# A change to a kernel

A Trainium2 kernel in raw Bass. Each change is traced through the code before it is run; then its result is given, and at the end why.

## The inputs

From the reference program:

~~~python
D_MODEL = 1024
BATCH = 1
SEQ = 256
DEPTH = 2
HEAD_DIM = 64
ROPE_THETA = 500000.0
ROPE_FRAC = 4
EPS = 1e-6
Q_BLOCK = 128
A_WIDTH = D_MODEL // 2
A_GROUPS = 4
A_GDIM = A_WIDTH // A_GROUPS
A_CHUNK = 128
B_HEADS = 8
B_QK_DIM = 32
B_V_DIM = 2 * B_QK_DIM
B_WIDTH = B_HEADS * B_V_DIM
C_WIDTH = D_MODEL // 2
C_KERNEL = 31
D_HEADS = 8
D_KV_GROUPS = 2
D_WIDTH = D_HEADS * HEAD_DIM
CMP_BLOCK = 32
CMP_STRIDE = 16
CMP_HIDDEN = 2 * HEAD_DIM
SLC_BLOCK = 64
SLC_TOPK = 16
WINDOW = 512
MEM_TOKENS = 256
M_HEADS = 4
M_WIDTH = M_HEADS * HEAD_DIM
MIX_WIDTH = A_WIDTH + B_WIDTH + M_WIDTH
EVEN_SPLITS = (A_WIDTH, A_WIDTH, A_WIDTH,
               2 * B_HEADS * B_QK_DIM, 2 * B_HEADS * B_QK_DIM, B_WIDTH, B_WIDTH,
               M_WIDTH, M_WIDTH)
ODD_SPLITS = (C_WIDTH, C_WIDTH, C_WIDTH,
              D_WIDTH, 6 * D_KV_GROUPS * HEAD_DIM, 3 * D_HEADS, D_WIDTH,
              M_WIDTH, M_WIDTH)
EVEN_IN = sum(EVEN_SPLITS)
ODD_IN = sum(ODD_SPLITS)
DEPTH_2 = 1
def setup_inputs(seed=0):
    out = dict(first_inputs(seed))
    for name, value in second_inputs(seed + 1).items():
        if name != "x":
            out[name + "_2"] = value
    return out
def setup_inputs(seed=0):
    import zlib
    import numpy as np
    out = dict(_drawn_inputs(seed))
    spreads = {}
    factors = {'mem_norm': 8.0,
     'l0_a_vnorm': 5.371,
     'l0_b_qnorm': 3.176,
     'l0_b_knorm': 3.023,
     'l0_b_lk1': 3.407,
     'l0_b_lq2': 200.0,
     'l0_b_subln': 3.843,
     'l0_m_qnorm': 8.0,
     'l0_m_knorm': 8.0,
     'l1_c_conv_b': 4.896,
     'l1_c_norm': 3.642,
     'l1_d_qnorm': 8.0,
     'l1_d_knorm': 8.0,
     'l1_d_cmp_pos_k': 21.539,
     'l1_d_cmp_pos_v': 31.072,
     'l1_m_qnorm': 8.0,
     'l1_m_knorm': 8.0,
     'norm1_w_2': 4.024,
     'merge_gate_b_2': 8.0,
     'ret_gn_w_2': 21.809,
     'lru_conv_b_2': 20.762,
     'lru_b_r_2': 49.715,
     'lru_b_i_2': 41.483,
     'norm2_w_2': 13.13,
     'ffn_conv_b_2': 19.313,
     'norm_f_w_2': 22.813}
    for name, (base, spread) in spreads.items():
        noise = np.random.default_rng([zlib.crc32(name.encode()), seed]).standard_normal(out[name].shape)
        drawn = base * np.exp(spread * noise) if base else spread * noise
        out[name] = __import__('jax').numpy.asarray(drawn.astype(out[name].dtype))
    for name, factor in factors.items():
        out[name] = (out[name] * factor).astype(out[name].dtype)
    return out
~~~

## The kernel

This version passes the check below. Parts that the changes do not touch are left out, as marked.

~~~python
from contextlib import ExitStack
import numpy as np
import concourse.bass as bass
from concourse import mybir
F32 = mybir.dt.float32
F32R = mybir.dt.float32r
I32 = mybir.dt.int32
ALU = mybir.AluOpType
ACT = mybir.ActivationFunctionType
AX_X = mybir.AxisListType.X
P = 128
S = 256
T = S // P
D = 1024
KT = D // P
CH = 512
HC = CH // 2
HALF = KT * HC
# ... lines 19 to 30 left out
N_CMP = 15
RET_HEADS = 4
FFN_STEPS = 6
EARLY = [("ident", P), ("causal", 3 * P), ("tril_t", P), ("cos0", 2 * 4), ("sin0", 2 * 4),
         ("mem_norm", KT), ("l0_norm", KT), ("a_vnorm", 512), ("a_bs", 4), ("a_ws_t", 512),
         ("b_qnorm", 32), ("b_knorm", 32), ("b_lq1", 32), ("b_lk1", 32), ("b_lq2", 32), ("b_lk2", 32),
         ("b_subln", 64), ("m0_qnorm", 64), ("m0_knorm", 64), ("m1_qnorm", 64), ("m1_knorm", 64),
         ("l1_norm", KT), ("cos1", 2 * 8), ("sin1", 2 * 8), ("cos_cmp", 8), ("sin_cmp", 8),
         ("cmp_mask", 2 * 16), ("cmp_valid", 2), ("conv_w", 4 * 31), ("conv_b", 4), ("c_norm", 512),
         ("d_qnorm", 64), ("d_knorm", 64), ("cmp_pos", 32), ("cmp_w2", 128), ("inv_freq", 64)]
LATE = [("norm1", KT), ("decay", RET_HEADS * 3 * P), ("ret_gn", KT), ("merge_b", 2 * KT), ("lru_conv_w", KT * 4),
        ("lru_conv_b", KT), ("lru_b_r", KT), ("lru_b_i", KT), ("lru_lambda", KT), ("norm2", KT),
# ... lines 43 to 52 left out
def out_halves(layer):
    return [(f"out{layer}_r", 0)] + [(f"out{layer}", c) for c in range(4)]
def both(names):
    return [(n, h) for n in names for h in range(2)]
HALVES = (both(["kv0", "kv1", "b_q", "b_k", "m_qg0", "b_v"] + L0_FILL) + out_halves(0)
# ... lines 58 to 63 left out
class Ring:
    def __init__(self, full, free, names):
        self.full, self.free, self.names = full, free, names
        self.index = {n: i for i, n in enumerate(names)}
        self.after = {}
# ... lines 69 to 86 left out
        self.sem, self.names, self.done = sem, names, 0
# ... lines 88 to 92 left out
    def wait(self, eng, name):
        eng.wait_ge(self.sem, self.names.index(name) + 1)
class Chain:
    def __init__(self, eng, sem):
        self.eng, self.sem, self.count = eng, sem, 0
# ... lines 98 to 101 left out
class Unit:
# ... lines 103 to 114 left out
    def seg(self, t):
        return slice(self.keys[0] * t, self.keys[0] * t + self.keys[t])
    def cols(self, t, kb):
        at = self.keys[0] * t + P * kb
        return slice(at, at + min(P, self.keys[t]))
UNITS0 = [Unit("mem", h) for h in range(4)] + [Unit("diff", h, m) for h in range(8) for m in range(2)]
UNITS1 = [Unit("mem", h) for h in range(4)] + [Unit(k, h) for h in range(8) for k in ("cmp", "slc", "win")]
FILL_MM = 4 * T * KT
def fill_after(i, n):
    return min(FILL_MM, FILL_MM * (i + 1) // n)
def pieces_at(i, n):
    before = fill_after(i - 1, n) // KT if i else 0
    return range(before, fill_after(i, n) // KT)
def xpose_names():
# ... lines 129 to 131 left out
    out += ["z0", "z1", "ym0", "ya0_0", "ya0_1", "yb0_0", "yb0_1"]
    out += [f"x1_{j}" for j in range(4)] + ["cmp", "dq0", "dq1", "hid_k", "hid_v", "dk0", "dk1", "hid_t", "kvc", "kc", "mq1"]
    out += [("unit", len(UNITS0) + i) for i in range(len(UNITS1))]
    out += ["yc0", "yc1", "ym1", "yb1_0", "yb1_1", "ya1_0", "ya1_1"]
# ... lines 136 to 138 left out
def proj_names():
    out = []
    for b in ["kv0", "kv1", "b_q", "b_k", "m_qg0", "b_v"] + L0_FILL + ["out0"] + \
            ["d_q", "dkv1", "dkv2", "m_qg1"] + L1_FILL + ["out1"] + \
# ... lines 143 to 150 left out
def build(nc, early_d, late_d, positions_d, x_d, mem_d, blocks_d, out_d):
    e_at, e_width = offsets(EARLY)
    l_at, l_width = offsets(LATE)
    half_index = {h: i for i, h in enumerate(HALVES)}
    half_done = {}
    with ExitStack() as ctx:
        def sb(name, shape, dt=F32):
            return ctx.enter_context(nc.sbuf_tensor(name, shape, dt))
        def sem(name):
            return ctx.enter_context(nc.semaphore(name))
        x = sb("x", [P, T, D])
        h_rows = sb("h_rows", [P, T, D])
        rows = sb("rows", [P, T, 4096])
        h_t = (sb("h_hi", [P, KT, S], F32R), sb("h_lo", [P, KT, S], F32R))
        y_t = (sb("y_hi", [P, KT, S], F32R), sb("y_lo", [P, KT, S], F32R))
# ... lines 166 to 177 left out
        half_bias = sb("half_bias", [P, 4 * KT])
        decay_coef = sb("decay_coef", [P, 2, KT])
        lam_exp_in = sb("lam_exp_in", [P, KT])
# ... lines 181 to 211 left out
        psum = ctx.enter_context(nc.psum_tensor("psum", [P, 8, 512], F32))
        PROJ_BANK, SCORE_BANK, XPOSE_BANK, OUT_BANK = 0, 2, 4, 6
# ... lines 214 to 219 left out
        def tile_of(c0, f):
            return rows[:, f // 4, c0 + S * (f % 4):c0 + S * (f % 4 + 1)]
        def pair_of(c0, i):
            return rows[:, i // 2, c0 + 512 * (i % 2):c0 + 512 * (i % 2 + 1)]
# ... lines 224 to 229 left out
        SRC = ([f"{n}{j}" for n in ("mem", "x0_") for j in range(4)] + ["ym0", "ya0_0", "ya0_1", "yb0_0", "yb0_1"]
               + [f"x1_{j}" for j in range(4)] + ["cmp", "ym1", "yb1_0", "yb1_1", "ya1_0", "ya1_1"]
# ... lines 232 to 238 left out
        proj = Ring([sem(f"proj_full{i}") for i in range(2)], [sem(f"proj_free{i}") for i in range(2)], proj_names())
        xpose = Ring([sem(f"xpose_full{i}") for i in range(2)], [sem(f"xpose_free{i}") for i in range(2)],
                     xpose_names())
        n_units = len(UNITS0) + len(UNITS1)
        score = Ring([sem(f"score_full{i}") for i in range(2)], [sem(f"score_free{i}") for i in range(2)],
                     list(range(len(UNITS0))) + [("out0", 2), ("out0", 3)] + list(range(len(UNITS0), n_units))
                     + [("out1", 2), ("out1", 3)] + list(range(n_units, n_units + RET_HEADS)))
# ... lines 246 to 250 left out
        normed = Milestones(sem("normed"), ["mem", "x0", "mk0", "mk1", "q", "k", "mq0", "a_v", "y_m0", "y_a0", "y_b",
                                               "x1", "dq", "dk", "hid", "kc", "mq1", "conv", "y_m1",
                                               "y_d", "y_c", "x2", "rq", "rk", "g_ret", "x3"])
        NORMS = [("mem", 2), ("x0", 2), ("mk0", 8), ("mk1", 8), ("q", 32), ("k", 32), ("mq0", 8), ("a_v", 8),
                 ("y_b", 16), ("x1", 2), ("dq", 16), ("dk", 8), ("kc", 2), ("mq1", 8), ("y_c", 2), ("x2", 2), ("gn0", 4), ("gn1", 4),
                 ("x3", 2), ("final", 2)]
        mean_ready = Milestones(sem("mean_ready"), [n for n, _ in NORMS])
        rstd_ready = Milestones(sem("rstd_ready"), [n for n, _ in NORMS])
        squares = Milestones(sem("squares"), ["mem", "x0", "x1", "x2", "x3", "final"])
        lam_dots = sem("lam_dots")
        lam_exp = sem("lam_exp")
        gate_m = Milestones(sem("gate_m"), [0, 1])
        fill_act = Milestones(sem("fill_act"), [(0, k, p) for p in range(8) for k in (("square", "tanh") if p < 4 else ("tanh",))] +
# ... lines 264 to 269 stand in the diff
        yc_tanh = sem("yc_tanh")
        yc_normed = sem("yc_normed")
        sin_args, sin_ready = sem("sin_args"), sem("sin_ready")
        lru_coef = sem("lru_coef")
        lam_neg, lam_neg_exp = sem("lam_neg"), sem("lam_neg_exp")
        lru_in = sem("lru_in")
        lru_exp = sem("lru_exp")
        lru_ratio, lru_root = sem("lru_ratio"), sem("lru_root")
        y_lru_ready = sem("y_lru_ready")
        ret_sums = sem("ret_sums")
        ret_decayed = sem("ret_decayed")
        g_tanh = sem("g_tanh")
        mix_tanh = sem("mix_tanh")
# ... lines 283 to 288 left out
        def wait_half(eng, half):
            eng.wait_ge(w_lo_ready, 2 * (half_index[half] + 1))
        def split_part(w, q):
            return w[:, q // 2 % SPLIT_SLOTS, q % 2 * QUARTER:(q % 2 + 1) * QUARTER]
        def half_view(half, cols=HC):
            i = half_index[half] % SPLIT_SLOTS
# ... lines 295 to 297 left out
        def turned(eng, *names):
            for name in names:
                xpose.read(eng, name)
# ... lines 301 to 324 left out
        def _(pe):
            begun = [0]
            def begin(half):
                assert half_index[half] == begun[0]
                begun[0] += 1
                wait_half(pe, half)
            def ends(half, sem_, value):
                half_done[half_index[half]] = (sem_, value)
            def fill(ring, mm, name):
                ring.filled(mm, name)
                ring.after[name] = begun[0]
            def full_value(ring, name):
                return ring.full[ring.slot(name)], ring.index[name] // len(ring.full) + 1
            def products(out, lhs, rhs, start, stop, shared_bank=False):
                nc.tensor.matmul(out, lhs[0], rhs[0], start=start, stop=False, skip_group_check=shared_bank)
                nc.tensor.matmul(out, lhs[0], rhs[1], start=False, stop=False, skip_group_check=shared_bank)
                return nc.tensor.matmul(out, lhs[1], rhs[0], start=False, stop=stop, skip_group_check=shared_bank)
            def pick(pair, *at):
                return [part[at] for part in pair]
            def rows_piece(name, half, src, cols=HC):
                proj.claim(pe, (name, half))
                begin((name, half))
                w = half_view((name, half))
                for t in range(T):
                    for k in range(KT):
                        mm = products(psum[:, PROJ_BANK + proj.slot((name, half)), t * HC:t * HC + cols],
                                      pick(src, slice(None), k, slice(t * P, (t + 1) * P)),
                                      pick(w, slice(None), k, slice(0, cols)), k == 0, k == KT - 1)
                        if t == T - 1 and k == KT - 1:
                            fill(proj, mm, (name, half))
                            ends((name, half), *full_value(proj, (name, half)))
                        if k % 2 == 1:
                            yield
            def features_piece(name, half, src):
                proj.claim(pe, (name, half))
                begin((name, half))
                w = half_view((name, half))
                for a in range(2):
                    for k in range(KT):
                        mm = products(psum[:, PROJ_BANK + proj.slot((name, half)), a * S:(a + 1) * S],
                                      pick(w, slice(None), k, slice(a * P, (a + 1) * P)),
                                      pick(src, slice(None), k, slice(None)), k == 0, k == KT - 1)
                        if a == 1 and k == KT - 1:
                            fill(proj, mm, (name, half))
                            ends((name, half), *full_value(proj, (name, half)))
# ... lines 370 to 375 left out
            def turn_pair(name, tiles):
                xpose.claim(pe, name)
                bank = psum[:, XPOSE_BANK + xpose.slot(name), :]
                for j in range(2):
                    for t in range(T):
                        at = j * S + t * P
                        mm = nc.tensor.transpose(bank[:, at:at + P], tiles(j, t), ident)
                fill(xpose, mm, name)
            def out_rest(layer):
                half = (f"out{layer}_r", 0)
                begin(half)
                w = half_view(half, D)
                turned(pe, f"ym{layer}")
                for c in range(4):
                    ring, bank = out_ring(c)
                    use = (f"out{layer}", c)
                    ring.claim(pe, use)
                    for t in range(T):
                        for k in range(2):
                            mm = products(psum[:, bank + ring.slot(use), t * HC:(t + 1) * HC],
# ... lines 396 to 415 stand in the diff
                    mm = nc.tensor.matmul(psum[:, SCORE_BANK + score.slot(i), u.seg(t)],
                                          q[:, t * P:(t + 1) * P], k[:, 0:u.keys[t]], start=True, stop=True)
                fill(score, mm, i)
            def unit_turn(i, u):
                pe.wait_ge(probs_ready, i + 1)
                xpose.claim(pe, ("unit", i))
                bank = psum[:, XPOSE_BANK + xpose.slot(("unit", i)), :]
                for n, (t, kb) in enumerate(u.blocks):
                    rows_ = u.cols(t, kb).stop - u.cols(t, kb).start
                    mm = nc.tensor.transpose(bank[0:rows_, n * P:(n + 1) * P], logits[:, i % 3, u.cols(t, kb)], ident)
                fill(xpose, mm, ("unit", i))
            def unit_values(i, u, v, col, first, last):
                xpose.read(pe, ("unit", i))
                for n, (t, kb) in enumerate(u.blocks):
                    ends = n + 1 == len(u.blocks) or u.blocks[n + 1][0] != t
                    mm = nc.tensor.matmul(psum[:, OUT_BANK + t, col:col + 64],
                                          probs_t[0:v(kb).shape[0], i % 2, n * P:(n + 1) * P],
                                          v(kb), start=(first and kb == 0), stop=(last and ends),
                                          skip_group_check=True)
                mm.then_inc(pv_done, 1)
# ... lines 436 to 438 left out
            for j in range(4):
                turn_pair(f"mem{j}", lambda a, t: rows[:, t, (2 * j + a) * P:(2 * j + a + 1) * P])
            turned(pe, "mem2", "mem3")
            project("kv0", y_t)
            normed.wait(pe, "x0")
            for j in range(4):
                turn_pair(f"x0_{j}", lambda a, t: h_rows[:, t, (2 * j + a) * P:(2 * j + a + 1) * P])
            project("kv1", y_t)
            turned(pe, "x0_2", "x0_3")
            project("b_q", h_t)
            for l in range(2):
                normed.wait(pe, f"mk{l}")
                turn_pair(f"mk{l}", lambda a, t: mkv[:, l, t, a * P:(a + 1) * P])
            project("b_k", h_t)
            normed.wait(pe, "q")
            for j in range(2):
                turn_pair(f"q{j}", lambda a, t: rows[:, t, 1536 + (2 * j + a) * P:1536 + (2 * j + a + 1) * P])
            project("m_qg0", h_t)
            normed.wait(pe, "k")
            for j in range(2):
                turn_pair(f"k{j}", lambda a, t: rows[:, t, 2048 + (2 * j + a) * P:2048 + (2 * j + a + 1) * P])
            project("b_v", h_t)
            normed.wait(pe, "mq0")
            turn_pair("mq0", lambda a, t: rows[:, t, 3584 + a * P:3584 + (a + 1) * P])
            turned(pe, "k0", "k1", "mq0")
            turned(pe, "q0", "q1", "mk0", "mk1")
# ... lines 465 to 475 left out
            def layer_units(units, base, operands, fill, group_starts):
                filler = (s for name in fill for t in range(T)
                          for s in (features_piece if name in ("c_a", "c_b") else rows_piece)(name, t, h_t))
# ... lines 479 to 491 left out
                        unit_values(base + i - 2, units[i - 2], *operands(units[i - 2])[2:])
                for _ in filler:
                    pass
            layer_units(UNITS0, 0, operands0, L0_FILL, {4: "mem0"})
            pe.wait_ge(ws_ready, 1)
            normed.wait(pe, "a_v")
            for t in range(T):
                xpose.claim(pe, f"z{t}")
                for g in range(4):
                    mm = nc.tensor.matmul(psum[:, XPOSE_BANK + xpose.slot(f"z{t}"), g * P:(g + 1) * P],
                                          ws_masked[:, g * P:(g + 1) * P], rows[:, t, 512 + g * P:512 + (g + 1) * P],
                                          start=True, stop=True)
# ... lines 504 to 518 stand in the diff
            turned(pe, "x1_2", "x1_3")
            project("d_q", h_t)
            project("dkv1", h_t)
            chunk_read(pe, "dkv1")
            turn_pair("cmp", lambda a, t: rows[:, t, 512 + a * P:512 + (a + 1) * P])
            normed.wait(pe, "dq")
            for j in range(2):
                turn_pair(f"dq{j}", lambda a, t: rows[:, t, (2 * j + a) * P:(2 * j + a + 1) * P])
            project("dkv2", h_t, (HC, 24))
            src_lo.wait(pe, "cmp")
            for half in range(2):
                begin(("cmp_w1", half))
                w1 = half_view(("cmp_w1", half), P)
                for r, name in ((0, "hid_k"), (64, "hid_v")):
                    if half == 0:
                        xpose.claim(pe, name)
                    for j in range(16):
                        mm = products(psum[0:2 * N_CMP, XPOSE_BANK + xpose.slot(name), 0:P],
                                      [part[r:r + 64, half, :, :, j].rearrange("p g n -> p (g n)") for part in cmp_parts],
                                      pick(w1, slice(r, r + 64), j), (half, j) == (0, 0), (half, j) == (1, 15))
                    if half == 1:
                        fill(xpose, mm, name)
                        for h in range(2):
                            ends(("cmp_w1", h), *full_value(xpose, name))
            normed.wait(pe, "dk")
            for j in range(2):
                turn_pair(f"dk{j}", lambda a, t: rows[:, t, 3072 + (2 * j + a) * P:3072 + (2 * j + a + 1) * P])
            project("m_qg1", h_t)
            normed.wait(pe, "hid")
            xpose.claim(pe, "hid_t")
            for c in range(2):
                mm = nc.tensor.transpose(psum[:, XPOSE_BANK + xpose.slot("hid_t"), c * 2 * N_CMP:(c + 1) * 2 * N_CMP],
                                         hid_rows[:, c, :], ident[0:2 * N_CMP, 0:2 * N_CMP])
            fill(xpose, mm, "hid_t")
            turned(pe, "hid_t")
            xpose.claim(pe, "kvc")
            for c in range(2):
                for g in range(2):
                    at = (2 * c + g) * 64
                    mm = nc.tensor.matmul(psum[0:N_CMP, XPOSE_BANK + xpose.slot("kvc"), at:at + 64],
                                          hid[:, c, g * N_CMP:(g + 1) * N_CMP], E("cmp_w2")[:, c * 64:(c + 1) * 64],
                                          start=True, stop=True)
            fill(xpose, mm, "kvc")
            normed.wait(pe, "kc")
            xpose.claim(pe, "kc")
            for g in range(2):
                mm = nc.tensor.transpose(psum[:, XPOSE_BANK + xpose.slot("kc"), g * 16:(g + 1) * 16],
                                         kc_rows[0:16, g].rearrange("p a d -> p (a d)"), ident[0:16, 0:16])
            fill(xpose, mm, "kc")
            normed.wait(pe, "mq1")
            turn_pair("mq1", lambda a, t: rows[:, t, 1536 + a * P:1536 + (a + 1) * P])
            turned(pe, "dq0", "dq1", "dk0", "dk1", "kc", "mq1")
# ... lines 571 to 577 left out
                    k, v = kc_t[r:r + 64, g, :], lambda kb: kvc[0:16, 1, g, :]
                else:
                    j = 2 * (u.kind == "win") + g
                    k, v = k_t[r:r + 64, j, :], lambda kb: rows[:, kb, 1024 + 64 * j:1024 + 64 * (j + 1)]
                return q_t[r:r + 64, u.head // 2, :], k, v, 64 * u.head, u.kind == "cmp", u.kind == "win"
            layer_units(UNITS1, len(UNITS0), operands1, L1_FILL, {0: "diff", 4: "mem1"})
            normed.wait(pe, "conv")
            for t in range(T):
                xpose.claim(pe, f"yc{t}")
                for f in range(4):
                    mm = nc.tensor.transpose(psum[:, XPOSE_BANK + xpose.slot(f"yc{t}"), f * P:(f + 1) * P],
                                             conv_out[:, f, t * P:(t + 1) * P], ident)
# ... lines 590 to 604 stand in the diff
            turned(pe, "x2_2", "x2_3")
            def project_features(name, src):
                for half in range(2):
                    for _ in features_piece(name, half, src):
                        pass
            project_features("x_lru0", h_t)
            project_features("x_lru1", h_t)
            project("r_q", h_t)
            project("r_k", h_t)
            project_features("y_lru0", h_t)
            project_features("y_lru1", h_t)
            for c, name in enumerate(("rq", "rk")):
                normed.wait(pe, name)
                for j in range(2):
                    turn_pair(f"{name}{j}", lambda a, t: rows[:, t, c * 512 + (2 * j + a) * P:c * 512 + (2 * j + a + 1) * P])
            src_lo.wait(pe, "xc")
            begin(("lru_w", 0))
            begin(("lru_w", 1))
            lru_w = [[part.rearrange("p (b k) j -> p b k j", b=4) for part in half_view(("lru_w", c))] for c in range(2)]
            for b in range(4):
                for c, name in enumerate("ri"):
# ... lines 626 to 628 left out
                    for j in range(2):
                        for k in range(2):
                            mm = products(bank[:, j * S:(j + 1) * S],
                                          pick(lru_w[c], slice(None), b, k, slice(j * P, (j + 1) * P)),
                                          pick(y_t, slice(None), 2 * b + k, slice(None)), k == 0, k == 1)
                    fill(proj, mm, use)
                    proj.after[use] -= 1
                    ends(("lru_w", c), *full_value(proj, use))
            project("r_v0", h_t)
            project("r_v1", h_t)
            turned(pe, "rq0", "rq1", "rk0", "rk1")
            chunk_read(pe, "r_v0")
            chunk_read(pe, "r_v1")
            def retention_scores(h):
# ... lines 643 to 646 left out
                fill(score, nc.tensor.matmul(bank[:, S:S + P], k_t[:, h, P:S], q_t[:, h, P:S], start=True, stop=True), i)
            def retention_values(h):
# ... lines 649 to 655 left out
                fill(xpose, nc.tensor.matmul(bank[:, S:2 * S], s_t[:, 2 * P:3 * P], v[1], start=False, stop=True),
# ... lines 657 to 662 left out
            project("g_ret0", h_t)
            project("g_ret1", h_t)
            for name in MIX_ORDER[0:4]:
                project_features(name, h_t)
            normed.wait(pe, "g_ret")
            for j in range(4):
                turn_pair(f"ret_y{j}", lambda a, t: h_rows[:, t, (2 * j + a) * P:(2 * j + a + 1) * P])
# ... lines 670 to 672 left out
            turned(pe, "ret_y2", "ret_y3")
            project_features("ret_o0", h_t)
            project_features("ret_o1", h_t)
# ... lines 676 to 679 left out
            for j in range(4):
                turn_pair(f"x3_{j}", lambda a, t: h_rows[:, t, (2 * j + a) * P:(2 * j + a + 1) * P])
            turned(pe, "x3_2", "x3_3")
            def ffn_down(i):
                for h in range(2):
                    src_lo.wait(pe, f"ffn{2 * i + h}")
                    begin((f"down{i}", h))
                    w = half_view((f"down{i}", h), D)
                    for k in range(2):
                        for t in range(T):
                            for half in range(2):
                                mm = products(psum[:, 4 + 2 * t + half, :],
                                              pick(y_t, slice(None), 4 * (i % 2) + 2 * h + k, slice(t * P, (t + 1) * P)),
                                              pick(w, slice(None), k, slice(half * CH, (half + 1) * CH)),
                                              (i, h, k) == (0, 0, 0), (i, h, k) == (FFN_STEPS - 1, 1, 1))
                    mm.then_inc(down_done, 1)
                    ends((f"down{i}", h), down_done, 2 * i + h + 1)
            for i in range(FFN_STEPS):
                project_features(f"up_g{i}", h_t)
                project_features(f"up_v{i}", h_t)
# ... lines 700 to 703 left out
        def _(act):
            link = Chain(act, act_chain)
            split = [0]
            def split_to(n):
                while split[0] < min(n, len(HALVES)):
                    j = split[0]
                    if j >= SPLIT_SLOTS:
                        act.wait_ge(*half_done[j - SPLIT_SLOTS])
                    for q in (2 * j, 2 * j + 1):
                        act.wait_ge(quarter_landed[q % RAW_SLOTS], 16 * (q // RAW_SLOTS + 1))
                        nc.scalar.activation(split_part(w_hi, q), raw[:, q % RAW_SLOTS, :],
                                             ACT.Copy).then_inc(w_hi_ready, 1)
                    split[0] += 1
            def arrive(ring, name):
                split_to(ring.after[name] + LEAD)
                ring.arrived(act, name)
            def settle(ring, name):
                split_to(ring.after[name] + LEAD)
                ring.read(act, name)
# ... lines 723 to 747 left out
            def copy_chunk(name, dst, cols=(HC, HC)):
                for half in range(2):
                    arrive(proj, (name, half))
                    c = slice(half * HC, half * HC + cols[half])
# ... lines 752 to 754 left out
            def unit_exp(i, u):
                split_to(score.after[i] + LEAD - 1)
# ... lines 757 to 762 left out
                split_to(score.after[i] + LEAD)
                act.wait_ge(exp_done, i + 1)
            def unit_evac(i, u):
                arrive(xpose, ("unit", i))
                if i >= 2:
                    split_to(pv_after[i - 2] + LEAD)
# ... lines 769 to 779 left out
            split_to(LEAD)
            sources_hi("mem", y_t, E("mem_norm"))
            copy_chunk("kv0", mkv[:, 0])
            sources_hi("x0_", h_t, E("l0_norm"))
# ... lines 784 to 796 left out
            def fill_half(layer, p, name, gelu):
                arrive(proj, name)
                if layer == 1 and p < 2:
# ... lines 800 to 802 left out
                if layer == 1 and p < 4:
                    return
                if p >= 2:
                    settle(proj, (([L0_FILL, L1_FILL][layer])[(p - 2) // 2], p % 2))
                src = bank_of(name)
                if gelu:
                    fill_act.mark(nc.scalar.activation(act_tmp[:, p % 2, :], src, ACT.Square), (layer, "square", p), act)
                else:
                    fill_act.mark(nc.scalar.activation(act_tmp[:, p % 2, :], src, ACT.Tanh, scale=0.5),
                                  (layer, "tanh", p), act)
            def fill_tanh(layer, p):
                fill_poly.wait(act, (layer, p))
                fill_act.mark(nc.scalar.activation(act_tmp[:, p % 2, :], act_tmp[:, p % 2, :], ACT.Tanh, scale=GELU_C),
                              (layer, "tanh", p), act)
            def layer_units(layer, units, base, fill, groups):
                n = len(units)
                for i in range(n + 2):
                    if i < n:
                        unit_exp(base + i, units[i])
                        for p in pieces_at(i, n):
                            gelu = layer == 0 and p < 4
                            fill_half(layer, p, (fill[p // 2], p % 2), gelu)
                            if gelu:
                                fill_tanh(layer, p)
                    if 1 <= i <= n:
                        unit_evac(base + i - 1, units[i - 1])
                    for last, name, dst, width in groups:
                        if i == last + 2:
                            split_to(pv_after[base + last] + LEAD)
                            act.wait_ge(pv_done, base + last + 1)
                            for t in range(T):
                                ins = nc.scalar.activation(dst(t), psum[:, OUT_BANK + t, 0:width], ACT.Copy)
                            heads_out.mark(ins, name, act)
            layer_units(0, UNITS0, 0, L0_FILL,
                        [(3, "mem0", lambda t: rows[:, t, 3584:3840], 256),
                         (19, "diff", lambda t: rows[:, t, 1536:2048], 512)])
# ... lines 839 to 844 stand in the diff
            x_ready.wait(act, "x1")
            square_sums("x1", x)
            sources_hi("x1_", h_t, E("l1_norm"))
            copy_chunk("d_q", rows[:, :, 0:512])
            copy_chunk("dkv1", rows[:, :, 512:1024])
            upper("cmp", cmp_parts[0], cmp_blocks)
            copy_chunk("dkv2", rows[:, :, 1024:1304], (HC, 24))
            nc.scalar.activation(gates[:, :, :], rows[:, :, 1280:1304], ACT.Tanh, scale=0.5).then_inc(gates_tanh, 1)
            act.wait_ge(gates_tanh, 1)
            for j, name in enumerate("kv"):
                arrive(xpose, f"hid_{name}")
                hid_tanh.mark(nc.scalar.activation(act_tmp[0:2 * N_CMP, j, 0:P],
                                                   psum[0:2 * N_CMP, XPOSE_BANK + xpose.slot(f"hid_{name}"), 0:P],
                                                   ACT.Tanh, scale=0.5), name, act)
            copy_chunk("m_qg1", rows[:, :, 1536:2048])
            gate_m.mark(nc.scalar.activation(gate_tmp[:, :, :], rows[:, :, 1792:2048], ACT.Tanh, scale=0.5), 1, act)
            layer_units(1, UNITS1, len(UNITS0), L1_FILL,
                        [(3, "mem1", lambda t: rows[:, t, 1536:1792], 256),
                         (27, "nsa", lambda t: rows[:, t, 3072:3584], 512)])
# ... lines 864 to 869 stand in the diff
            act.dma_start(late, late_d).then_inc(loaded["late"], 16)
            for j in range(2):
                source_hi(f"ya1_{j}", y_t[0][:, 2 * j:2 * j + 2, :], 0.25)
            split_to(score.after[("out1", 3)] + LEAD)
            x_ready.wait(act, "x2")
            square_sums("x2", x)
            act.wait_ge(loaded["late"], 16)
            sources_hi("x2_", h_t, L("norm1"))
            def copy_features(name, c0, i0, func=ACT.Copy):
                for half in range(2):
                    arrive(proj, (name, half))
                    proj.freed(nc.scalar.activation(pair_of(c0, i0 + half),
# ... lines 882 to 894 left out
            for b in range(4):
                for c, name in enumerate("ri"):
# ... lines 897 to 900 left out
                    for j in range(2):
                        f = 2 * b + j
                        dst = tile_of(3072, f) if name == "r" else act_tmp[:, b % 2, j * S:(j + 1) * S]
                        ins = nc.scalar.activation(dst, psum[:, PROJ_BANK + proj.slot(use), j * S:(j + 1) * S],
                                                   ACT.Tanh, scale=0.5, bias=half_bias[:, c * KT + f:c * KT + f + 1])
# ... lines 906 to 937 left out
            for name in MIX_ORDER[0:4]:
# ... lines 939 to 941 left out
                for half in range(2):
                    use = (name, half)
                    arrive(proj, use)
                    for a in range(2):
                        f = 4 * b + 2 * half + a
                        ins = nc.scalar.activation(
                            tile_of((1024, 2048)[c], f), bank_of(use)[:, a * S:(a + 1) * S], ACT.Tanh,
                            scale=0.5, bias=half_bias[:, (2 + c) * KT + f:(2 + c) * KT + f + 1])
                    proj.freed(ins, use, act)
            for j in range(4):
                source_hi(f"ret_y{j}", h_t[0][:, 2 * j:2 * j + 2, :], L("ret_gn")[:, 2 * j:2 * j + 2])
            for i in range(4):
                split_to(proj.after[(f"ret_o{i // 2}", i % 2)] + LEAD)
                upper(f"mix{i}", y_t[0][:, 2 * i:2 * i + 2, :].rearrange("p k s -> p (k s)"), pair_of(1024, i))
            split_to(proj.after[("mix_out1", 1)] + LEAD)
            x_ready.wait(act, "x3")
            square_sums("x3", x)
            sources_hi("x3_", h_t, L("norm2"))
            for i in range(FFN_STEPS):
                for half in range(2):
                    split_to(proj.after[(f"up_g{i}", half)] + LEAD)
# ... lines 963 to 966 left out
                for half in range(2):
                    split_to(proj.after[(f"up_v{i}", half)] + LEAD)
# ... lines 969 to 971 left out
            split_to(len(HALVES))
# ... lines 973 to 975 left out
        def _(vec):
# ... lines 977 to 979 left out
            def split_to(n):
                split[0] = max(split[0], min(n, len(HALVES)))
            def arrive(ring, name):
                split_to(ring.after[name] + LEAD)
                ring.arrived(vec, name)
            def settle(ring, name):
                split_to(ring.after[name] + LEAD)
                ring.read(vec, name)
# ... lines 988 to 994 left out
            def source_lo(name, pair, k, gain):
                arrive(xpose, name)
                src_hi.wait(vec, name)
                bank = psum[:, XPOSE_BANK + xpose.slot(name), :]
                for a in range(2):
                    g = gain if isinstance(gain, float) else gain[:, a:a + 1]
                    ins = V.scalar_tensor_tensor(pair[1][:, k + a, :], bank[:, a * S:(a + 1) * S], g,
                                                 pair[0][:, k + a, :].bitcast(F32), ALU.mult, ALU.subtract)
                xpose.freed(ins, name, vec)
            def sources_lo(names, pair, gain):
                for j in range(4):
                    source_lo(f"{names}{j}", pair, 2 * j, gain[:, 2 * j:2 * j + 2])
# ... lines 1007 to 1045 left out
            def heads(base, c0, g, d):
                return base[:, :, c0:c0 + g * d].rearrange("p t (g d) -> p t g d", d=d)
# ... lines 1048 to 1066 left out
            sources_lo("x0_", h_t, E("l0_norm"))
# ... lines 1068 to 1103 left out
            for j, (name, c0, gain, dst) in enumerate((("q", 1536, "b_qnorm", q_t), ("k", 2048, "b_knorm", k_t))):
                chunk_settled("b_" + name)
                v = heads(rows, c0, 16, 32)
# ... lines 1107 to 1148 left out
            def fill_piece(layer, p, name, dst, gelu):
                src = by_tokens(bank_of(name))
                tmp = by_tokens(act_tmp[:, p % 2, :])
                if gelu:
                    fill_act.wait(vec, (layer, "square", p))
                    link(V.tensor_scalar(tmp, tmp, GELU_A, 1.0, ALU.mult, ALU.add))
                    fill_poly.mark(V.tensor_tensor(tmp, tmp, src, ALU.mult), (layer, p), vec)
                fill_act.wait(vec, (layer, "tanh", p))
                proj.freed(V.scalar_tensor_tensor(dst, tmp, 1.0, src, ALU.add, ALU.mult), name, vec)
            def layer_units(layer, units, base, fill, factor, piece, extra):
# ... lines 1159 to 1181 left out
            split_to(pv_after[len(UNITS0) - 1] + LEAD)
# ... lines 1183 to 1185 left out
            for t in range(T):
                arrive(xpose, f"z{t}")
                for g in range(4):
                    c = slice(g * P, (g + 1) * P)
                    ins = V.scalar_tensor_tensor(rows[:, t, c], psum[:, XPOSE_BANK + xpose.slot(f"z{t}"), c],
                                                 E("a_bs")[:, g:g + 1], rows[:, t, c], ALU.add, ALU.mult)
                xpose.freed(ins, f"z{t}", vec)
            for t in range(T):
                settle(xpose, f"z{t}")
            normed.mark(V.memset(lam_tmp[:, 7:8], 0.0), "y_a0", vec)
            source_lo("ym0", h_t, 0, 0.5)
            for j in range(2):
# ... lines 1198 to 1203 stand in the diff
            for j in range(2):
                source_lo(f"yb0_{j}", y_t, 4 + 2 * j, 0.5 * (1.0 - LAM_INIT))
            def residual(layer):
                for c in range(4):
                    ring, bank = out_ring(c)
                    use = (f"out{layer}", c)
                    arrive(ring, use)
                    part = x[:, :, c * HC:(c + 1) * HC]
                    ring.freed(V.tensor_tensor(part, by_tokens(psum[:, bank + ring.slot(use), :]), part, ALU.add),
                               use, vec)
            residual(0)
            x_ready.mark(V.memset(lam_tmp[:, 7:8], 0.0), "x1", vec)
# ... lines 1216 to 1218 left out
            sources_lo("x1_", h_t, E("l1_norm"))
# ... lines 1220 to 1243 left out
            lower("cmp", cmp_parts, slice(None), cmp_blocks)
# ... lines 1245 to 1313 left out
            layer_units(1, UNITS1, len(UNITS0), L1_FILL,
                        lambda u: None if u.kind == "mem" else
                        gates[:, :, 3 * u.head + ("cmp", "slc", "win").index(u.kind)], piece1, extra1)
            for _ in conv:
                pass
            vec.wait_ge(conv_sums, 1)
            for f in range(4):
                ins = V.tensor_scalar(conv_out[:, f, :], conv_out[:, f, :], 0.5, E("conv_b")[:, f:f + 1],
                                      ALU.mult, ALU.add)
            normed.mark(ins, "conv", vec)
            for t in range(T):
                arrive(xpose, f"yc{t}")
                xpose.freed(V.tensor_copy(rows[:, t, 3584:4096], psum[:, XPOSE_BANK + xpose.slot(f"yc{t}"), :]),
# ... lines 1327 to 1340 stand in the diff
            link(V.scalar_tensor_tensor(rows[:, :, 3584:4096], act_tmp[:, :, :], 1.0, rows[:, :, 3584:4096],
                                        ALU.add, ALU.mult))
            normed.mark(V.tensor_tensor(rows[:, :, 3584:4096], rows[:, :, 3584:4096], rows[:, :, 2048:2560], ALU.mult),
                        "y_c", vec)
            for j in range(2):
                source_lo(f"ya1_{j}", y_t, 2 * j, 0.25)
            residual(1)
            x_ready.mark(V.memset(lam_tmp[:, 7:8], 0.0), "x2", vec)
            vec.wait_ge(loaded["late"], 16)
            norm_rows("x2", x, h_rows)
            sources_lo("x2_", h_t, L("norm1"))
            for n, name in enumerate(("lru_b_r", "lru_b_i")):
                link(V.tensor_scalar(half_bias[:, n * KT:(n + 1) * KT], L(name), 0.5, None, ALU.mult))
            link(V.tensor_scalar(half_bias[:, 2 * KT:], L("merge_b"), 0.5, None, ALU.mult))
            link(V.tensor_scalar(L("ret_gn"), L("ret_gn"), 0.5, None, ALU.mult))
            y, z, z2, acc = (scratch[:, n * KT:(n + 1) * KT] for n in range(4))
            link(V.tensor_scalar(y, L("lru_lambda"), -1.0, None, ALU.mult))
            link(V.tensor_tensor(scratch[:, 4 * KT:5 * KT], y, L("lru_lambda"), ALU.min))
            link(V.tensor_scalar(scratch[:, 5 * KT:6 * KT], y, 0.0, None, ALU.max))
            V.tensor_copy(lam_exp_in[:, :], scratch[:, 4 * KT:5 * KT]).then_inc(lam_neg, 1)
# ... lines 1361 to 1372 left out
            link(V.scalar_tensor_tensor(acc, acc, 2.0, scratch[:, 5 * KT:6 * KT], ALU.mult, ALU.add))
# ... lines 1374 to 1379 left out
            every = (slice(None),) * 3
# ... lines 1381 to 1403 left out
            for b in range(4):
                split_to(proj.after[("lru_i", b)] + LEAD)
# ... lines 1406 to 1420 left out
            for f in range(KT):
                ins = V.tensor_tensor(tile_of(3072, f), tile_of(3072, f), xc(f), ALU.mult)
            link(ins)
            for f in range(KT):
                ins = V.tensor_tensor_scan(xc(f), tile_of(0, f), tile_of(3072, f), 0.0, ALU.mult, ALU.add)
            link(ins)
            for f in range(KT):
# ... lines 1428 to 1461 left out
            sources_lo("ret_y", h_t, L("ret_gn"))
            for name, c0 in (("lru_o", 2048), ("ret_o", 1024)):
                for b in range(2):
                    for half in range(2):
# ... lines 1466 to 1468 left out
                        part = pair_of(c0, i)
                        proj.freed(V.scalar_tensor_tensor(part, part, 1.0, bank_of(use), ALU.add, ALU.mult), use, vec)
                        if name == "ret_o":
                            src_full.mark(V.tensor_tensor(part, part, pair_of(2048, i), ALU.add), f"mix{i}", vec)
                            src_hi.wait(vec, f"mix{i}")
                            at = (slice(None), slice(2 * i, 2 * i + 2), slice(None))
# ... lines 1475 to 1484 left out
            sources_lo("x3_", h_t, L("norm2"))
            for i in range(FFN_STEPS):
# ... lines 1487 to 1505 left out
                for half in range(2):
# ... lines 1507 to 1517 left out
                    lower(name, y_t, (slice(None), slice(k, k + 2), slice(None)),
                          hidden.rearrange("p (k s) -> p k s", k=2))
            split_to(len(HALVES))
# ... lines 1521 to 1532 left out
        def _(pool):
            link = Chain(pool, pool_chain)
            split = [0]
            def split_to(n):
                while split[0] < min(n, len(HALVES)):
                    j = split[0]
                    for q in (2 * j, 2 * j + 1):
                        pool.wait_ge(w_hi_ready, q + 1)
                        nc.gpsimd.tensor_tensor(split_part(w_lo, q), raw[:, q % RAW_SLOTS, :],
                                                split_part(w_hi, q).bitcast(F32), ALU.subtract).then_inc(w_lo_ready, 1)
                    split[0] += 1
# ... lines 1544 to 1555 left out
            for n, (name, width) in enumerate(NORMS):
                if name == "y_c":
                    conv = conv_steps()
                    pool.wait_ge(loaded["early"], 16)
                    for half in range(2):
                        split_to(proj.after[("c_a", half)] + LEAD)
                        proj.read(pool, ("c_a", half))
                    for i in range(CONV_FROM, len(UNITS1)):
                        split_to(score.after[len(UNITS0) + i] + LEAD)
# ... lines 1565 to 1568 left out
                split_to(norm_level[name])
# ... lines 1570 to 1572 left out
def layout(inputs):
# ... lines 1574 to 1588 left out
    ends = 16 * np.arange(N_CMP) + 31
    cosc, sinc = rope_tables(ends, 8, 500000.0)
    padded = lambda a: np.concatenate([a, np.zeros((P - len(a), a.shape[1]), np.float32)])
    cmp_far = np.full((S, 16), FAR, np.float32)
    cmp_far[:, :N_CMP] = np.where(ends[None, :] <= pos[:, None], 0, FAR)
# ... lines 1594 to 1684 left out
~~~

## The check

Each version is built for the chip and then run in the instruction-level simulator with its race detector on. The run must end, and the outputs must be finite and agree with the reference within bounds. A version can fail by a data race, a semaphore race, a deadlock, NaN or inf, wrong values, a read of memory that it has not written, or a refusal by the build. The simulator fills memory that was never written with NaN and refuses most reads of bytes that still belong to an earlier tile.

## Change 1, to the kernel above

~~~diff
--- before.py
+++ after.py
@@ -264,6 +264,7 @@
                               [(1, "tanh", p) for p in range(4, 8)])
         fill_poly = Milestones(sem("fill_poly"), [(0, p) for p in range(4)])
         ws_ready = sem("ws_ready")
+        rest_done = sem("rest_done")
         x_ready = Milestones(sem("x_ready"), ["x1", "x2", "x3", "final"])
         gates_tanh = sem("gates_tanh")
         hid_tanh = Milestones(sem("hid_tanh"), ["k", "v"])
@@ -396,20 +397,33 @@
                                           pick(h_t, slice(None), k, slice(t * P, (t + 1) * P)),
                                           pick(w, slice(None), k, slice(c * HC, (c + 1) * HC)),
                                           k == 0 and t == 0, False, shared_bank=True)
-                ends(half, *full_value(proj, (f"out{layer}", 0)))
-            def out_project(layer):
-                for c in range(4):
+                mm.then_inc(rest_done, 1)
+                ends(half, rest_done, layer + 1)
+            def out_project(layer, early_k, turn_others):
+                late_k = [k for k in range(KT) if k not in early_k]
+                def add(c, ks):
                     ring, bank = out_ring(c)
                     use = (f"out{layer}", c)
-                    begin(use)
                     w = half_view(use)
                     for t in range(T):
-                        for k in range(KT):
+                        for k in ks:
                             mm = products(psum[:, bank + ring.slot(use), t * HC:(t + 1) * HC],
                                           pick(y_t, slice(None), k, slice(t * P, (t + 1) * P)),
-                                          pick(w, slice(None), k, slice(None)), False, k == KT - 1, shared_bank=True)
-                    fill(ring, mm, use)
-                    ends(use, *full_value(ring, use))
+                                          pick(w, slice(None), k, slice(None)), False, k == late_k[-1],
+                                          shared_bank=True)
+                    if ks[-1] == late_k[-1]:
+                        fill(ring, mm, use)
+                        ends(use, *full_value(ring, use))
+                for c in range(2):
+                    begin((f"out{layer}", c))
+                    add(c, early_k)
+                turn_others()
+                add(0, late_k)
+                proj.after[(f"out{layer}", 0)] -= 1
+                add(1, late_k)
+                for c in range(2, 4):
+                    begin((f"out{layer}", c))
+                    add(c, [*early_k, *late_k])
             def unit_scores(i, u, q, k):
                 score.claim(pe, i)
                 for t in range(T):
@@ -504,15 +518,18 @@
                 fill(xpose, mm, f"z{t}")
             normed.wait(pe, "y_m0")
             turn_pair("ym0", lambda a, t: rows[:, t, 3840 + a * P:3840 + (a + 1) * P])
-            out_rest(0)
             normed.wait(pe, "y_a0")
             for j in range(2):
                 turn_pair(f"ya0_{j}", lambda a, t: rows[:, t, (2 * j + a) * P:(2 * j + a + 1) * P])
-            normed.wait(pe, "y_b")
-            for j in range(2):
-                turn_pair(f"yb0_{j}", lambda a, t: rows[:, t, 3072 + (2 * j + a) * P:3072 + (2 * j + a + 1) * P])
-            turned(pe, "ya0_0", "ya0_1", "yb0_0", "yb0_1")
-            out_project(0)
+            out_rest(0)
+            turned(pe, "ya0_0", "ya0_1")
+            def turn_last(c0, name, names):
+                normed.wait(pe, name)
+                for j in range(2):
+                    turn_pair(names[j], lambda a, t: rows[:, t, c0 + (2 * j + a) * P:c0 + (2 * j + a + 1) * P])
+                    xpose.after[names[j]] -= 1
+                turned(pe, *names)
+            out_project(0, range(0, 4), lambda: turn_last(3072, "y_b", ("yb0_0", "yb0_1")))
             normed.wait(pe, "x1")
             for j in range(4):
                 turn_pair(f"x1_{j}", lambda a, t: h_rows[:, t, (2 * j + a) * P:(2 * j + a + 1) * P])
@@ -590,15 +607,12 @@
                 fill(xpose, mm, f"yc{t}")
             normed.wait(pe, "y_m1")
             turn_pair("ym1", lambda a, t: rows[:, t, 1792 + a * P:1792 + (a + 1) * P])
-            out_rest(1)
             normed.wait(pe, "y_d")
             for j in range(2):
                 turn_pair(f"yb1_{j}", lambda a, t: rows[:, t, 2560 + (2 * j + a) * P:2560 + (2 * j + a + 1) * P])
-            normed.wait(pe, "y_c")
-            for j in range(2):
-                turn_pair(f"ya1_{j}", lambda a, t: rows[:, t, 3584 + (2 * j + a) * P:3584 + (2 * j + a + 1) * P])
-            turned(pe, "ya1_0", "ya1_1", "yb1_0", "yb1_1")
-            out_project(1)
+            out_rest(1)
+            turned(pe, "yb1_0", "yb1_1")
+            out_project(1, range(4, 8), lambda: turn_last(3584, "y_c", ("ya1_0", "ya1_1")))
             normed.wait(pe, "x2")
             for j in range(4):
                 turn_pair(f"x2_{j}", lambda a, t: h_rows[:, t, (2 * j + a) * P:(2 * j + a + 1) * P])
@@ -839,6 +853,7 @@
             source_hi("ym0", h_t[0][:, 0:2, :], 0.5)
             for j in range(2):
                 source_hi(f"ya0_{j}", y_t[0][:, 2 * j:2 * j + 2, :], 0.25)
+            split_to(half_index[("out0", 1)] + 1)
             for j in range(2):
                 source_hi(f"yb0_{j}", y_t[0][:, 4 + 2 * j:6 + 2 * j, :], 0.5 * (1.0 - LAM_INIT))
             split_to(score.after[("out0", 3)] + LEAD)
@@ -864,6 +879,7 @@
             source_hi("ym1", h_t[0][:, 0:2, :], 0.5)
             for j in range(2):
                 source_hi(f"yb1_{j}", y_t[0][:, 4 + 2 * j:6 + 2 * j, :], 0.5)
+            split_to(half_index[("out1", 1)] + 1)
             act.wait_ge(yc_normed, 1)
             nc.scalar.activation(act_tmp[:, :, :], rows[:, :, 3584:4096], ACT.Tanh, scale=0.5).then_inc(yc_tanh, 1)
             act.wait_ge(yc_tanh, 1)
@@ -1198,6 +1214,7 @@
                 source_lo(f"ya0_{j}", y_t, 2 * j, 0.25)
             heads_out.wait(vec, "diff")
             o = heads(rows, 1536, 8, 64)
+            split_to(half_index[("out0", 1)] + 1)
             link(grouped_norm("y_b", o, E("b_subln")))
             normed.mark(V.tensor_tensor(rows[:, :, 3072:3584], rows[:, :, 3072:3584], rows[:, :, 1536:2048], ALU.mult),
                         "y_b", vec)
@@ -1327,14 +1344,15 @@
                             f"yc{t}", vec)
             normed.mark(V.tensor_tensor(rows[:, :, 1792:2048], rows[:, :, 1536:1792], rows[:, :, 1792:2048], ALU.mult),
                         "y_m1", vec)
-            source_lo("ym1", h_t, 0, 0.5)
             split_to(pv_after[n_units - 1] + LEAD)
             heads_out.wait(vec, "nsa")
             normed.mark(V.tensor_tensor(rows[:, :, 2560:3072], rows[:, :, 2560:3072], rows[:, :, 3072:3584], ALU.mult),
                         "y_d", vec)
+            source_lo("ym1", h_t, 0, 0.5)
             for j in range(2):
                 source_lo(f"yb1_{j}", y_t, 4 + 2 * j, 0.5)
             yc = heads(rows, 3584, 1, 512)
+            split_to(half_index[("out1", 1)] + 1)
             grouped_norm("y_c", yc, E("c_norm")).then_inc(yc_normed, 1)
             vec.wait_ge(yc_normed, 1)
             vec.wait_ge(yc_tanh, 1)
~~~

### Trace

1. The diff, hunk by hunk.
   - (a) New semaphore `rest_done`.
   - (b) `out_rest` increments it on its last matmul and gives `(rest_done, layer + 1)` as the weight slot's release. `out_project` splits `k` into `early_k`/`late_k`, takes both columns 0 and 1 through the early part, then calls `turn_others`.
   - (c) PE layer 0: `out_rest(0)` moves behind the `ya0` turns, and `y_b` is turned inside `out_project`.
   - (d) PE layer 1: the same, with `yb1` early and `ya1` late.
   - (e, f) ACT: `split_to(half_index[("outL", 1)] + 1)` after the early sources.
   - (g) Vector: the same level before the `y_b` norm.
   - (h) Vector: `source_lo("ym1")` moves below the `y_d` mark, and the level is raised before the `y_c` norm.

2. Hunks (a, b), `rest_done`. The loops end at c=3, t=1, k=1, so `mm` is the last matmul reading the rest weights, and `mm.then_inc(rest_done, 1)` is its only increment. Layer 0 makes 1, layer 1 makes 2, matching `ends(half, rest_done, layer + 1)`. Could an earlier matmul still be reading the slot? The Trainium skill's TensorE page states that matmuls start and complete in program order, so the last completion covers the rest. Only PE increments it, and ACT's `act.wait_ge(*half_done[...])` is `>=`. The old release waited for the full count of `("out0", 0)`; the new one is earlier, but no later instruction reads that view.

3. `begin` order. `HALVES` has `outL_r`, then `outL` 0, 1, 2, 3. The calls run r, 0, 1, then 2, 3, so the assert holds. Let out_r have index R; out 0..3 are R+1..R+4. After `begin` of column 1, `begun` is R+3.

4. Accumulation. `out_rest` starts each column's bank once (`k == 0 and t == 0`) and leaves it open. Columns 0..3 use two rings through `out_ring`, whose body is left out, but the ring names put 2 and 3 on `score` and the rest on `proj`. Do the transposes inside `turn_others` clear bits in an open group? They go to `XPOSE_BANK` 4 and 5, while proj is 0, 1 and score is 2, 3. The zero region is one bank, so the partial sums survive.
   Layer 0, column 0: early k 0..3, then late 4..7, stop at 7, fill. Column 2: all 0..7, fill. Layer 1, column 1: early 4..7, late 0..3, stop at 3. Its `ks[-1]` is 7 for the early pass, not 3, so no early fill. Column 3 runs 4..7, 0..3 and fills. Every k is added once, and fills come in ring order 0, 1, 2, 3. The sum is complete.

5. Data for the early matmuls. Layer 0: `ya0_j` goes to `y_t` 2j, 2j+1, i.e. 0..3, and `turned(pe, "ya0_0", "ya0_1")` waits for the reads. The vector engine frees only after writing the low part (`xpose.freed(ins, name, vec)`), itself behind `src_hi.wait`. Layer 1: `yb1_j` goes to 4..7, matching `range(4, 8)`. The late k wait in `turn_last` through `turned(pe, *names)`. While `yb0` sources write 4..7, outstanding PE work reads 0..3 only. Older readers of 4..7 precede the transposes in PE order, and the writers wait for those in `arrive`. No overlap.

6. Transpose ring order. `xpose_names` has ym0, ya0_0, ya0_1, yb0_0, yb0_1 and ym1, yb1, ya1. PE now issues exactly that, as do ACT and the vector engine. The lambdas use `j`, `c0` immediately, inside `turn_pair`.

7. `after` values. The constants `SPLIT_SLOTS` and `LEAD` are left out. The `lru_w` code limits them: two halves are begun, `after` is lowered by one, and release comes only at b=3, so ACT at `lru_r` b=0 must not need the first of them; with N begun it splits up to index N-2+LEAD, needing N-2+LEAD-SPLIT_SLOTS ≤ N-3. Hence LEAD ≤ SPLIT_SLOTS-1.
   For `yb0`: `begun` R+3, `after` R+2, last split index R+1+LEAD, needing at most index R, the rest half, released by `rest_done` before the turn. For column 0: the same `after` R+2, same bound. Without the decrement, index R+1 would be needed before `yb0` is even sourced; that is closed by `xpose.after[names[j]] -= 1`.

8. Does anyone split halves R+1 and R+2 before PE waits for them? PE now needs both before turning `y_b`. ACT: after `ya0`, `split_to(R+3)` covers index R+2 and needs at most R+2-SPLIT_SLOTS. With two slots that is the rest half. Does `out_rest` depend on anything ACT does later? It needs `ym0` turned (ACT `source_hi`, vector `source_lo`, both before) and the rest half split. `ya0` now has `after` = R, so the split count is R+LEAD, at least R+1 with LEAD ≥ 1. That closes ACT.

9. Pool. It runs `split_to(norm_level[name])` for each norm. `norm_level` is set in left-out lines, but the raised vector level stands directly before `grouped_norm("y_b", ...)`. Pool's low parts of R, R+1, R+2 come in index order, each needing only ACT's high parts, so the rest half is served before a block on R+2. ACT reaches R+2 by step 8 before anything needing `y_b`. No cycle: PE's early pass waits on Pool, Pool on ACT, and with two slots ACT on `rest_done`, already issued.

10. After `y_b`: column 2 (R+3) needs with two slots column 0 filled, which happens in `add(0, late_k)`; column 3 needs column 1. ACT goes on to `split_to(score.after[("out0", 3)] + LEAD)`, which by the bound in step 7 asks at most for column 2 done. Pool takes those halves under the x1 norm. PE's fills need no claim there, since `out_rest` claimed all four. The chain drains.

11. Layer 1. Does moving `source_lo("ym1")` below `y_d` make a circle? PE turns `ym1`, then waits for `y_d`; the vector engine needs `heads_out` "nsa", marked in ACT's `layer_units` before `source_hi("ym1")`. The second `yb1` turn needs `ym1` freed, and the vector engine reaches that without PE. With the old order a rest-free path also existed; the new one only advances `y_d`. Does the earlier write of rows 2560:3072 lose an ordering? PE's unit operands read 1024..1280, ACT's "nsa" write at 3072:3584 is waited for, and ACT's `source_hi("ym1")` reads PSUM. ACT's split to R'+3 precedes `yc_normed`, and Pool's y_c level contains it. Closed.

12. Legality: the added instructions are one increment on a matmul and more matmuls of old shapes; no new memory. One semaphore is added to a count that, in the printed lines, is short of the 256 on the core, of which some are reserved.

13. The forecast: no fault has been met. The riskiest access is PE's demand for half `("outL", 1)` before the last source is turned, closed by the explicit `split_to(half_index[("outL", 1)] + 1)` on ACT and the vector engine together with the `rest_done` release. The remaining doubt lies in left-out constants; a deadlock would be the likeliest failure.

Verdict before the run: it passes the check (chance of passing: 87 in 100).

### Result

The version passed the check.

## Why change 1 passed

A near version deadlocked:

~~~text
DeadlockException: Deadlock detected!
simulate(): machine quiescent with 16 timeline(s) still parked — deadlock:
  Core 0: ACT waits for PE, PE waits for ACT.
  Core 0: ACT is stuck at I-8069 (EventSemaphore, just before kernel.py:726): proj
~~~

From that version to this one:

~~~diff
--- before.py
+++ after.py
@@ -265,4 +265,5 @@
         fill_poly = Milestones(sem("fill_poly"), [(0, p) for p in range(4)])
         ws_ready = sem("ws_ready")
+        rest_done = sem("rest_done")
         x_ready = Milestones(sem("x_ready"), ["x1", "x2", "x3", "final"])
         gates_tanh = sem("gates_tanh")
@@ -397,5 +398,6 @@
                                           pick(w, slice(None), k, slice(c * HC, (c + 1) * HC)),
                                           k == 0 and t == 0, False, shared_bank=True)
-                ends(half, *full_value(proj, (f"out{layer}", 0)))
+                mm.then_inc(rest_done, 1)
+                ends(half, rest_done, layer + 1)
             def out_project(layer, early_k, turn_others):
                 late_k = [k for k in range(KT) if k not in early_k]
~~~

The easiest break is the rest half's slot. `out_project` now begins columns 0 and 1 and runs their early products before `turn_others()`. Column 0 is filled only in `add(0, late_k)`, after that turn. ACT must split further halves before this, and its reuse rule is `act.wait_ge(*half_done[j - SPLIT_SLOTS])`. The release is right because `mm.then_inc(rest_done, 1)` sits on the last rest matmul and `ends(half, rest_done, layer + 1)` names that count: 1, then 2. The skill's TensorE page says matmuls complete in program order, so that increment covers every read of the slot.

The near version released the rest half with `full_value(proj, (f"out{layer}", 0))`. ACT then waited for column 0's fill, while PE needed ACT's split of column 1 or ACT's share of the last turn before it could fill column 0. The message fits: ACT is stuck on a `proj` semaphore and PE waits for ACT. Which of the two PE waits it was is not named. `SPLIT_SLOTS` is left out: two slots put the cycle at ACT's added `split_to`, and three slots with `LEAD` 2 at the `yb0` source. The rule comes from the code; the message confirms the cycle.

On a chip. No chip run of this version is shown, and a pass in the simulator leaves that open.

The trace in hindsight. The forecast was right. Steps 2 and 7 decided it: the rest half is released before the last turn. One phrase in step 11 is false: "the vector engine reaches that without PE". `source_lo("ym1")` calls `arrive(xpose, name)`, which waits for PE's `ym1` turn; it is safe because that turn is issued before PE waits for `y_d`. Step 12's "more matmuls of old shapes" is false too: each column still takes every `k` once, as step 4 says, so the matmul count is unchanged and only the order differs. The other counts hold on recount: four rest columns, `rest_done` 1 and 2, `after` R+2, last index R+1+LEAD. Steps 8 and 10 assume two slots, and step 7's bound leans on `lru_w` alone. Steps 9 to 11 guess Pool's `norm_level`, whose lines are left out. The pass settles these doubts for the simulator.

To carry over. When a matmul group is split around a later turn, check that each weight slot's release fires at its own last reader, not at a fill that now lies behind a half needing that slot.
